# A change to a kernel

A Trainium2 kernel in raw Bass. Each change is traced through the code before it is run; then its result is given, and at the end why.

## The inputs

From the reference program:

~~~python
D_MODEL = 2048
BATCH = 1
SEQ = 256
DEPTH = 2
CHUNK = 64
RET_WIDTH = D_MODEL // 2
RET_HEADS = 4
RET_HEAD_DIM = RET_WIDTH // RET_HEADS
ROPE_BASE = 10000.0
RET_GN_EPS = 1e-5
RWKV_WIDTH = D_MODEL - RET_WIDTH
RWKV_HEAD_DIM = 64
RWKV_HEADS = RWKV_WIDTH // RWKV_HEAD_DIM
RWKV_LN_EPS = 64e-5
DECAY_RANK = _rwkv_lora_rank(1.8, 0.5)
ICLR_RANK = _rwkv_lora_rank(1.8, 0.5)
VRES_RANK = _rwkv_lora_rank(1.3, 0.5)
GATE_RANK = _rwkv_lora_rank(0.6, 0.8)
RET_IN = 4 * RET_WIDTH
RWKV_IN = 3 * RWKV_WIDTH + DECAY_RANK + ICLR_RANK + GATE_RANK
EVEN_IN = RET_IN + RWKV_IN
LRU_WIDTH = D_MODEL
LRU_BLOCK = 256
LRU_BLOCKS = LRU_WIDTH // LRU_BLOCK
CONV_WIDTH = 4
LRU_C = 8.0
D_FF = 4 * D_MODEL
NORM_EPS = 1e-6
N_EVEN = (DEPTH + 1) // 2
N_ODD = DEPTH // 2
kernel_name = 'hybrid_retention_rwkv7_rglru_trunk'
~~~

The reference program's inputs, by name, type and shape:

~~~text
x: float32 [1, 256, 2048]
ev_norm: float32 [1, 2048]
ev_w_in: float32 [1, 2048, 7456]
ev_w_out: float32 [1, 2048, 2048]
rw_mu: float32 [1, 3360]
rw_w0: float32 [1, 1024]
rw_w2: float32 [1, 64, 1024]
rw_a0: float32 [1, 1024]
rw_a2: float32 [1, 64, 1024]
rw_g2: float32 [1, 160, 1024]
rw_k_k: float32 [1, 1024]
rw_k_a: float32 [1, 1024]
rw_r_k: float32 [1, 16, 64]
rw_lnx_w: float32 [1, 1024]
rw_lnx_b: float32 [1, 1024]
rw_v0: float32 [0, 1024]
rw_v1: float32 [0, 1024, 32]
rw_v2: float32 [0, 32, 1024]
od_norm: float32 [1, 2048]
od_w_in: float32 [1, 2048, 4096]
od_conv_w: float32 [1, 4, 2048]
od_conv_b: float32 [1, 2048]
od_gx_w: float32 [1, 8, 256, 256]
od_gx_b: float32 [1, 2048]
od_ga_w: float32 [1, 8, 256, 256]
od_ga_b: float32 [1, 2048]
od_lam: float32 [1, 2048]
od_w_out: float32 [1, 2048, 2048]
ff_norm: float32 [2, 2048]
ff_w1: float32 [2, 2048, 8192]
ff_w2: float32 [2, 8192, 2048]
final_norm: float32 [2048]
~~~

## The kernel

This version passes the check below. Parts that the changes do not touch are left out, as marked.

~~~python
from contextlib import ExitStack
import concourse.bass as bass
from concourse import mybir
ALU = mybir.AluOpType
ACT = mybir.ActivationFunctionType
AX_X = mybir.AxisListType.X
F32 = mybir.dt.float32
F32R = mybir.dt.float32r
P = 128
T = 256
HALVES = T // P
D = 2048
KT = D // P
WIDE = 512
UNITS = 8
KU = KT // UNITS
# ... lines 17 to 19 left out
RET_W = 1024
RET_HEADS = 4
RW_BLOCKS = 8
LEVELS = 6
CONV = 4
SLAB = 212832
LORA_W = 288
# ... lines 27 to 34 left out
COLS = {}
# ... lines 36 to 39 left out
NPAR = sum(n for _, n in COLS.values())
CIDENT, CONES, CLEVEL, CSTRICT, CINCL, CSEG = 0, 128, 256, 256 + 128 * LEVELS, 384 + 128 * LEVELS, 448 + 128 * LEVELS
NCONST = CSEG + 256
def trunk(nc, x_in, params, consts, cossin, rdecay, ev_w_in, ev_w_out, rw_w2, rw_a2, rw_g2, od_w_in, gx_w, ga_w,
          od_w_out, ff_w1, ff_w2, final_norm, out):
    ctx = ExitStack()
    with ctx:
        def sb(name, shape, dt=F32, scope=ctx):
            return scope.enter_context(nc.sbuf_tensor(name, shape, dt))
        sems = {}
        def sem(name):
            if name not in sems:
                sems[name] = ctx.enter_context(nc.semaphore(name))
            return sems[name]
# ... lines 54 to 69 left out
        x = lasting("x", [P, HALVES, D])
        xT_hi = lasting("xT_hi", [P, KT, T], F32R)
        xT_lo = lasting("xT_lo", [P, KT, T], F32R)
        raw = lasting("raw", [P, RING, KU, WIDE])
        w_hi = lasting("w_hi", [P, RING, KU, WIDE], F32R)
        w_lo = lasting("w_lo", [P, RING, KU, WIDE], F32R)
        par = lasting("par", [P, NPAR])
        con = lasting("con", [P, NCONST])
        ssq = lasting("ssq", [P, 4, HALVES])
        rstd = lasting("rstd", [P, HALVES])
        lam = lasting("lam", [P, 6, KT])
        stg = lasting("stg", [P, 2, HALVES, WIDE])
        junk = lasting("junk", [P, WIDE])
        ident = con[:, CIDENT:CIDENT + P]
# ... lines 84 to 90 left out
        ret_tok = early("ret_tok", [P, 8, HALVES, WIDE])
        z = early("z", [P, 3 * RW_BLOCKS, T])
        rw = Region(early.at)
        lora_in = rw("lora_in", [P, 4, T])
        lora_w = rw("lora_w", [P, 3, P])
# ... lines 96 to 110 left out
        table_d = rt("table_d", [P, RET_HEADS, HALVES, T])
        scores = rt("scores", [P, 2, HALVES, T])
        rstat, rmean, rdev = (rw("rstat", [P, HALVES, 6]), rw("rmean", [P, RET_HEADS, HALVES, 2]),
                              rw("rdev", [P, RET_HEADS, HALVES]))
# ... lines 115 to 123 left out
        acc = [ctx.enter_context(nc.psum_tensor(f"acc{i}", [P, WIDE], F32)) for i in range(4)]
        tp = [ctx.enter_context(nc.psum_tensor(f"tp{i}", [P, WIDE], F32)) for i in range(4)]
        def pcol(name, k):
            return par[:, COLS[name][0] + k:COLS[name][0] + k + 1]
        def xT(kt):
            return xT_hi[:, kt, :], xT_lo[:, kt, :]
        def hid(kt):
            a, b = (hidA_hi, hidA_lo) if kt < KT // 2 else (hidB_hi, hidB_lo)
            return a[:, kt % (KT // 2), :], b[:, kt % (KT // 2), :]
# ... lines 133 to 139 stand in the diff
        def wait_count(eng, s, value):
            if not isinstance(value, int) or value > 0:
                eng.wait_ge(s, value)
        def load_unit(sp, n, j, w, row0, col0, wide=WIDE):
            wait_count(sp, lo_ready, 8 * n + j - RING + 1)
            src = w[bass.ds(row0 + j * KU * P, KU * P), bass.ds(col0, wide)].rearrange("(k p) n -> p k n", p=P)
            sp.dma_start(raw[:, j % RING, :, 0:wide], src).then_inc(raw_landed[j % RING], 16)
        def split_hi(act, n, j, wide=WIDE):
            act.wait_ge(raw_landed[j % RING], 16 * (2 * n + j // RING + 1))
            wait_count(act, unit_used, 8 * n + j - RING + 1)
            act.activation(w_hi[:, j % RING, :, 0:wide], raw[:, j % RING, :, 0:wide], ACT.Copy).then_inc(hi_ready, 1)
        def split_lo(dve, n, j, wide=WIDE):
            dve.wait_ge(hi_ready, 8 * n + j + 1)
            dve.tensor_tensor(w_lo[:, j % RING, :, 0:wide], raw[:, j % RING, :, 0:wide],
                              w_hi[:, j % RING, :, 0:wide], ALU.subtract).then_inc(lo_ready, 1)
        def multiply_part(pe, n, part, lhs, bank, wide=WIDE):
# ... lines 156 to 159 left out
            o, tok = acc[2 * bank + h][:, 0:wide], slice(h * P, (h + 1) * P)
# ... lines 161 to 166 left out
        def multiply_unit(pe, n, j, lhs, bank, wide=WIDE):
            for part in range(4 * j, 4 * j + 4):
                multiply_part(pe, n, part, lhs, bank, wide)
        def sp_group(sp, g, w, row0, col0, side=None):
            for j in range(UNITS):
                row = row0 + (D // 2 if j < UNITS // 2 else -(D // 2)) if g.get("swap") else row0
                load_unit(sp, g["n"], j, w, row, col0, g["wide"])
                if side:
                    side("sp", sp, j)
        def pe_group(pe, g, lhs, prev=None, side=None):
            if g["free"]:
                pe.wait_ge(*g["free"])
            for j in range(UNITS):
# ... lines 180 to 183 left out
                elif g["need"] is not None and j in (0, 6):
                    pe.wait_ge(lhs_ready, g["need"][j // 6])
                multiply_unit(pe, g["n"], j, lhs, g["bank"], g["wide"])
                if side:
                    side("pe", pe, j)
        def act_group(act, g, prev=None, side=None):
            for j in range(UNITS):
                split_hi(act, g["n"], j, g["wide"])
# ... lines 192 to 197 left out
        def dve_group(dve, g, prev=None, side=None):
            for j in range(UNITS):
                split_lo(dve, g["n"], j, g["wide"])
# ... lines 201 to 208 left out
        def act_evacuate(act, g):
            if g["post"] in ("square", "z"):
                act.wait_ge(unit_used, 8 * (g["n"] + 1))
                act.wait_ge(rstd_ready, g["norm"])
                wait_count(act, t_done[g["bank"]], g["tused"])
                for h in range(HALVES):
                    last = act.activation(stg[:, g["bank"], h, 0:g["wide"]], acc[2 * g["bank"] + h][:, 0:g["wide"]],
                                          g.get("func", ACT.Relu if g["post"] == "square" else ACT.Copy),
                                          scale=rstd[:, h:h + 1])
                    last.then_inc(stg_written, 1)
        def pool_square(pool, g):
            pool.wait_ge(stg_written, 2 * g["stg"] + 2)
            s = stg[:, g["bank"], :, :]
            pool.tensor_tensor(s, s, s, ALU.mult).then_inc(squared, 1)
        def pe_post(pe, g):
            b = g["bank"]
            if g["post"] == "x":
# ... lines 226 to 232 stand in the diff
            else:
                if g["post"] == "square":
                    pe.wait_ge(squared, g["hid"] + 1)
                else:
                    pe.wait_ge(stg_written, 2 * g["stg"] + 2)
                src = lambda h, c: stg[:, b, h, c * P:min((c + 1) * P, g["wide"])]
            if g["tp"]:
                pe.wait_ge(*g["tp"])
            for c in range(-(-g["wide"] // P)):
                for h in range(HALVES):
                    s = src(h, c)
                    last = nc.tensor.transpose(tp[2 * b + c // 2][0:s.shape[1], (c % 2) * T + h * P:(c % 2) * T + (h + 1) * P],
                                               s, ident)
            last.then_inc(t_done[b], 1)
        def act_after_transpose(act, g):
            b = g["bank"]
# ... lines 249 to 255 stand in the diff
                    act.activation(junk[:, :], x[:, h, g["col"]:g["col"] + WIDE], ACT.Square,
                                   accum_out=ssq[:, g["col"] // WIDE, h:h + 1]).then_inc(ssq_done, 1)
                if g["transposed"]:
                    act.wait_ge(t_done[b], g["tused"] + 1)
                    for c in range(4):
                        kt = g["col"] // P + c
                        act.activation(xT_hi[:, kt, :], tp[2 * b + c // 2][:, (c % 2) * T:(c % 2 + 1) * T], ACT.Copy,
                                       scale=pcol(g["gain"], kt)).then_inc(t_hi, 1)
                if g["col"] == 3 * WIDE and g.get("summed", True):
# ... lines 265 to 271 left out
        def dve_evacuate(dve, g):
            if g["post"] == "x" and not g.get("loaded"):
                dve.wait_ge(unit_used, 8 * (g["n"] + 1))
                for h in range(HALVES):
                    xs = x[:, h, g["col"]:g["col"] + WIDE]
                    last = dve.tensor_tensor(xs, acc[2 * g["bank"] + h][:, :], xs, ALU.add)
                last.then_inc(x_updated, 1)
        def dve_after_transpose(dve, g):
            b = g["bank"]
            if g["post"] == "x":
                if g["transposed"]:
                    for c in range(4):
                        kt = g["col"] // P + c
# ... lines 285 to 288 left out
                if g["col"] == 3 * WIDE and g.get("summed", True):
                    dve.wait_ge(ssq_done, HALVES * (g["xs"] + 1))
# ... lines 291 to 300 left out
            if g["post"] == "z":
                for c in range(-(-g["wide"] // (2 * P))):
                    dve.wait_ge(t_done[b], g["tused"] + 1)
                    g["move"](dve, c, tp[2 * b + c]).then_inc(z_ready, 1)
        def dve_finish_norm(dve, g):
            if g["post"] == "x" and g["col"] == 3 * WIDE and g.get("summed", True):
                dve.wait_ge(std_ready, g["norm"])
                dve.reciprocal(rstd[:, :], rstd[:, :]).then_inc(rstd_ready, 1)
        def step(role, eng, g, w, row0, col0, lhs, prev, side=None):
            if role == "sp":
                sp_group(eng, g, w, row0, col0, side)
            elif role == "pe":
                pe_group(eng, g, lhs, prev, side)
            elif role == "act":
                act_group(eng, g, prev, side)
            elif role == "dve":
                dve_group(eng, g, prev, side)
            elif prev and prev["post"] == "square":
                pool_square(eng, prev)
        def finish(role, eng, prev):
            if role == "pe":
                pe_post(eng, prev)
            elif role == "act":
                act_evacuate(eng, prev)
                act_after_transpose(eng, prev)
            elif role == "dve":
                dve_evacuate(eng, prev)
                dve_after_transpose(eng, prev)
                dve_finish_norm(eng, prev)
            elif role == "pool" and prev["post"] == "square":
                pool_square(eng, prev)
        def load_posts(gain):
            return [dict(post="x", loaded=True, transposed=True, gain=gain, col=k * WIDE, bank=k % 2, wide=WIDE,
                         tused=k // 2, tp=(lhs_ready, 4 * (k - 1)) if k > 1 else None, xu=0, xs=k, thi=4 * k,
                         lhs=4 * k, norm=1) for k in range(4)]
        def residual(c, k, gain, q=0, last=True):
            return dict(n=c["n"] + k, bank=k % 2, post="x", col=k * WIDE, transposed=last and gain is not None, gain=gain,
                        summed=last, wide=WIDE, tused=c["tused"][k % 2] + k // 2, xu=c["xu"] + k, xs=c["xs"] + k,
                        thi=c["thi"] + 4 * k, lhs=c["lhs"] + 4 * k, tp=(lhs_ready, c["lhs"] + 4 * max(k - 1, 0)),
                        norm=c["norm"] + 1)
        def mlp_group(c, q, g, gain):
            n, lhs0 = c["n"] + 8 * q, c["lhs"] + 8 * q
            if g < 4:
                free = (x_updated, c["xu"] + 4 * (q - 1) + g + 3) if g < 2 else (stg_written, 2 * (c["stg"] + 4 * q + g - 1))
                return dict(n=n + g, bank=g % 2, post="square", g=g, wide=WIDE, free=free, need=(c["lhs"] - 4, c["lhs"]),
                            tused=c["tused"][g % 2] + 2 * q + g // 2, stg=c["stg"] + 4 * q + g, hid=c["hid"] + 4 * q + g,
# ... lines 347 to 352 left out
            r["free"] = (stg_written, 2 * (c["stg"] + 4 * q + g - 1)) if k < 2 else (x_updated, at["xu"] + k - 1)
            r["need"] = (lhs0 + 6, lhs0 + 8)
            return r
        def mlp(role, eng, layer, c, prev, gain):
            w1, w2 = ff_w1[layer], ff_w2[layer]
            def part(q, g, prev):
                if g < 4:
                    step(role, eng, mlp_group(c, q, g, gain), w1, 0, q * D + g * WIDE, xT, prev)
                else:
                    step(role, eng, mlp_group(c, q, g, gain), w2, q * D, (g - 4) * WIDE, hid, prev)
            part(0, 0, prev)
            with eng.Fori(0, QUARTERS - 1) as q:
# ... lines 365 to 369 left out
            return mlp_group(c, QUARTERS - 1, 7, gain)
        def after_mlp(c, gain):
            t = 4 if gain else 0
            return dict(n=c["n"] + 32, tused=[v + 8 + t // 2 for v in c["tused"]], stg=c["stg"] + 16, hid=c["hid"] + 16,
                        xu=c["xu"] + 16, xs=c["xs"] + 4, thi=c["thi"] + 32 + 4 * t, lhs=c["lhs"] + 32 + 4 * t,
                        norm=c["norm"] + 1)
# ... lines 376 to 382 stand in the diff
            if c == 0:
                return dve.tensor_copy(z_lora[:, 0:2, :], bank[:, :].rearrange("p (c t) -> p c t", c=2))
            return dve.tensor_copy(z_lora[0:32, 2, :], bank[0:32, 0:T])
        LORA = dict(n=0, bank=0, post="z", wide=LORA_W, free=None, need=(12, 16), tused=2, stg=0, norm=1,
                    tp=(lhs_ready, 16), move=lora_move)
        def rkv(i, odd):
            v = 2 * i + odd
            def move(dve, c, bank):
                return dve.tensor_copy(z[:, bass.ds(4 * v + 2 * c, 2), :], bank[:, :].rearrange("p (c t) -> p c t", c=2))
            return dict(n=1 + v, bank=1 - odd, post="z", wide=WIDE, need=None, stg=1 + v, norm=1, move=move,
# ... lines 393 to 406 stand in the diff
        class Own:
            def __init__(self, eng, name, it=0, per=0):
                self.eng, self.sem, self.base, self.per, self.k = eng, sem(name), it * per, per, 0
            def __call__(self, ins):
                self.k += 1
                ins.then_inc(self.sem, 1)
                self.eng.wait_ge(self.sem, self.base + self.k)
            def end(self):
                assert not self.per or self.k == self.per, self.k
# ... lines 416 to 421 left out
        def over_chunks(col, wide=P):
            return con[:, col:col + wide].rearrange("p (o n) -> p o n", o=1).broadcast_to((P, NCHUNK, wide))
        def pcol_at(name, p):
            return par[:, bass.ds(p + COLS[name][0], 1)]
        def z_at(p, block):
            return z[:, bass.ds(p + block, 1), :].rearrange("p o t -> p (o t)")
        def mix_difference(dve, own, dst, src, rows=P):
            dve.tensor_tensor(dst[0:rows, 1:T], src[0:rows, 0:T - 1], src[0:rows, 1:T], ALU.subtract).then_inc(own, 1)
            dve.tensor_scalar(dst[0:rows, 0:1], src[0:rows, 0:1], -1.0, None, ALU.mult).then_inc(own, 1)
        def rwkv_zero(dve):
            for t in (v_bd, beta_bd, key_bd, kappa_bd):
                dve.memset(t[:, :, :], 0.0).then_inc(sem("rw_zeroed"), 1)
            for t in (lora_in[64:128, 0, :], lora_in[0:64, 1, :], lora_in[32:64, 3, :], lora_in[64:128, 3, :],
                      lora_w[32:64, 2, :], lora_w[64:128, 2, :]):
                dve.memset(t, 0.0).then_inc(sem("rw_zeroed"), 1)
            dve.memset(decay[:, :, 0:1], 1.0).then_inc(sem("rw_zeroed"), 1)
        def load_front_lora(pool, p):
            cols = bass.ds(p * P, P)
            pool.dma_start(lora_w[0:64, 0, :], rw_w2[:, cols]).then_inc(sem("front_lora_landed"), 16)
            pool.dma_start(lora_w[64:128, 0, :], rw_a2[:, cols]).then_inc(sem("front_lora_landed"), 16)
        def load_gate_lora(pool, p):
            cols = bass.ds(p * P, P)
            pool.dma_start(lora_w[:, 1, :], rw_g2[0:P, cols]).then_inc(sem("gate_lora_landed"), 16)
            pool.dma_start(lora_w[0:32, 2, :], rw_g2[P:P + 32, cols]).then_inc(sem("gate_lora_landed"), 16)
        def rwkv_prepare_dve(dve):
            for i, name in enumerate(("w0", "a0")):
# ... lines 448 to 458 stand in the diff
                   .then_inc(sem("lora_mixed"), 1)
        def rwkv_prepare_act(act):
            once(act, "rw_zeroed", 11)
            once(act, "lora_mixed", 3)
            done = sem("lora_inputs")
            act.activation(lora_in[0:64, 0, :], out_t[0:64], ACT.Tanh).then_inc(done, 1)
            act.activation(lora_in[64:128, 1, :], out_t[64:128], ACT.Copy).then_inc(done, 1)
            act.activation(lora_in[:, 2, :], cen_t, ACT.Sigmoid).then_inc(done, 1)
            act.activation(lora_in[0:32, 3, :], csq_t[0:32], ACT.Sigmoid).then_inc(done, 1)
            once(act, "half_bias_ready", 2)
        def dve_front_mix(dve, q):
# ... lines 470 to 477 stand in the diff
            for i, (t, block) in enumerate(((kk_t, K_BLOCK), (b_t, R_BLOCK), (km_t, V_BLOCK))):
                dve.wait_ge(dif, 6 * q + 2 * i + 2)
                dve.scalar_tensor_tensor(z_at(q, block), t, pcol_at("mu", q + block), z_at(q, block), ALU.mult, ALU.add)\
                   .then_inc(sem("mixed"), 1)
        def dve_front_decay(dve, own, q):
            dve.wait_ge(sem("tanh_ready"), 2 * q + 1)
            own(dve.tensor_scalar(thw_t, thw_t, 1.0, None, ALU.add))
            dve.tensor_tensor_scan(sum_t, con[:, CSEG:CSEG + T], thw_t, 0.0, ALU.mult, ALU.add)\
               .then_inc(sem("log_decay_ready"), 1)
            dve.wait_ge(sem("tanh_ready"), 2 * q + 2)
            own(dve.tensor_scalar(iclr_t, iclr_t, 0.5, 0.5, ALU.mult, ALU.add))
        def dve_front_key(dve, own, q):
# ... lines 490 to 498 stand in the diff
            own(dve.scalar_tensor_tensor(kk_t, z_at(q, K_BLOCK), pcol_at("k_k", q), nrm_t, ALU.mult, ALU.mult))
            own(dve.tensor_tensor(b_t, kk_t, iclr_t, ALU.mult))
            own.end()
        def dve_front_keys(dve, q):
            dve.wait_ge(sem("decay_ready"), 2 * q + 2)
            for a, b in HEADS:
                dve.tensor_tensor(beta_bd[a, :, b], chunks(b_t[a]), chunks(em_t[a]), ALU.mult).then_inc(sem("kappa_ready"), 1)
            for a, b in HEADS:
                dve.tensor_tensor(key_bd[a, :, b], chunks(km_t[a]), chunks(em_t[a]), ALU.mult).then_inc(sem("kappa_ready"), 1)
            dve.scalar_tensor_tensor(sq_t, z_at(q, R_BLOCK), pcol_at("r_k", q), km_t, ALU.mult, ALU.mult)\
               .then_inc(sem("bonus_in"), 1)
        def dve_front_kappa(dve, q):
            for a, b in HEADS:
                dve.tensor_tensor(kappa_bd[a, :, b], chunks(kk_t[a]), decay[a, :, 0:CHUNK], ALU.mult).then_inc(sem("kappa_ready"), 1)
        def dve_front_rho(dve, q):
            dve.tensor_tensor(chunks(rho_t), chunks(z_at(q, R_BLOCK)), decay[:, :, 1:CHUNK + 1], ALU.mult)\
               .then_inc(sem("kappa_ready"), 1)
# ... lines 516 to 526 stand in the diff
            act.activation(decay[:, :, 1:CHUNK + 1], chunks(sum_t), ACT.Exp, scale=-DECAY_C / 2).then_inc(sem("decay_ready"), 1)
            act.activation(em_t, sum_t, ACT.Exp, scale=DECAY_C / 2).then_inc(sem("decay_ready"), 1)
        def act_front_root(act, q):
            act.wait_ge(sem("kk_sum_read"), q + 1)
            act.activation(nrm_t, nrm_t, ACT.Sqrt).then_inc(sem("kk_root_ready"), 1)
        def act_front_v(act, q):
            for a, b in HEADS:
                act.activation(v_bd[a, :, b], chunks(z_at(q, V_BLOCK)[a]), ACT.Copy).then_inc(sem("v_ready"), 1)
# ... lines 535 to 551 stand in the diff
            mm(bank[:, 0:T], ones, out_t).then_inc(sem("mean_done"), 1)
        def pe_variance(pe, n, bank=acc[0]):
            pe.wait_ge(sem("gate_lora_landed"), 32 * (n + 1))
            pe.wait_ge(sem("centred_square"), n + 1)
            mm(bank[:, 0:T], ones, csq_t)
            mm(bank[:, T:2 * T], lora_w[:, 1, :], lora_in[:, 2, :], last=False)
            mm(bank[:, T:2 * T], lora_w[:, 2, :], lora_in[:, 3, :], first=False).then_inc(sem("variance_done"), 1)
        def dve_centre(dve, n, bank=acc[0]):
            dve.wait_ge(sem("mean_done"), n + 1)
            dve.scalar_tensor_tensor(cen_t, bank[:, 0:T], -1.0 / CHUNK, out_t, ALU.mult, ALU.add).then_inc(sem("centred"), 1)
        def act_centre_square(act, n):
            act.wait_ge(sem("centred"), n + 1)
            act.activation(csq_t, cen_t, ACT.Square).then_inc(sem("centred_square"), 1)
        def dve_variance(dve, n, bank=acc[0]):
            dve.wait_ge(sem("variance_done"), n + 1)
            dve.tensor_scalar(csq_t, bank[:, 0:T], 1.0 / CHUNK, RW_EPS, ALU.mult, ALU.add).then_inc(sem("variance_ready"), 1)
        def act_deviation(act, n):
            act.wait_ge(sem("variance_ready"), n + 1)
            act.activation(csq_t, csq_t, ACT.Sqrt).then_inc(sem("deviation_ready"), 1)
        def dve_inverse_deviation(dve, own, n):
            dve.wait_ge(sem("deviation_ready"), n + 1)
            own(dve.reciprocal(csq_t, csq_t))
        def dve_affine(dve, own, n):
            own(dve.tensor_tensor(cen_t, cen_t, csq_t, ALU.mult))
            own(dve.tensor_scalar(cen_t, cen_t, pcol_at("lnx_w", n), pcol_at("lnx_b", n), ALU.mult, ALU.add))
        def dve_add_bonus(dve, own, n):
            dve.wait_ge(sem("bonus_ready"), n + 1)
            own(dve.tensor_tensor(cen_t, cen_t, bon_t, ALU.add))
        def dve_gate(dve, own, n, bank=acc[0]):
            dve.tensor_tensor(cen_t, cen_t, bank[:, T:2 * T], ALU.mult).then_inc(sem("gated"), 1)
            own.end()
        def act_result_hi(act, n):
            act.wait_ge(sem("gated"), n + 1)
            act.activation(hidB_hi[:, bass.ds(n, 1), :].rearrange("p o t -> p (o t)"), cen_t, ACT.Copy).then_inc(sem("rw_hi"), 1)
        def dve_result_lo(dve, n):
            dve.wait_ge(sem("rw_hi"), n + 1)
            dve.tensor_tensor(hidB_lo[:, bass.ds(n, 1), :].rearrange("p o t -> p (o t)"), cen_t,
# ... lines 589 to 591 left out
        def rwkv_pool(pool, p, gate, front, turns=None):
# ... lines 593 to 605 left out
            if front:
                pool.wait_ge(sem("lora_done"), p + 2)
                load_front_lora(pool, p + 2)
        def rwkv_dve(dve, p, norm, front):
            g, q = RET_N + p, p + 1
            own = Own(dve, "dve_own", p, 4)
            front_own = Own(dve, "front_own", q, 7)
            norm_own = Own(dve, "norm_own", p - 1, 4)
# ... lines 614 to 628 left out
            dve.wait_ge(sem("tokens_done"), 3 * p + 2)
            dve.tensor_tensor(key_bd[:, :, :], over_chunks(CIDENT), level_a[:, :, :], ALU.subtract).then_inc(sem("inv_start"), 1)
# ... lines 631 to 637 left out
                    dve.wait_ge(sem("tokens_done"), 3 * p + 3)
# ... lines 639 to 664 left out
            for c in range(NCHUNK - 1):
                if c == 0:
                    dve.wait_ge(sem("bonus_done"), p + 1)
                    dve.tensor_tensor(bon_t, acc[0][:, 0:T], z_at(p, V_BLOCK), ALU.mult).then_inc(sem("bonus_ready"), 1)
# ... lines 669 to 692 left out
        def rwkv_act(act, p, norm, front):
            g, q = RET_N + p, p + 1
            act.wait_ge(sem("tokens_done"), 3 * p + 1)
# ... lines 696 to 702 left out
            act.wait_ge(sem("tokens_done"), 3 * p + 2)
# ... lines 704 to 706 left out
            act.wait_ge(sem("tokens_done"), 3 * p + 3)
            act.activation(beta_tok[:, :, :], in_chunks(tp[3][:, :]), ACT.Copy, scale=-1.0).then_inc(sem("tokens_ready"), 1)
# ... lines 709 to 743 left out
            act.activation(out_t, tp[1][:, 0:T], ACT.Copy).then_inc(sem("out_copied"), 1)
            act.wait_ge(unit_used, 8 * (g + 1))
            for h in range(HALVES):
                act.activation(ret_tok[:, bass.ds(p, 1), h, :].rearrange("p o n -> p (o n)"), acc[2 + h][:, :], ACT.Copy,
                               scale=rstd[:, h:h + 1]).then_inc(stg_written, 1)
            if front:
                split_hi(act, g + 1, 1)
        def more(pe, p, parts, m):
            due = min(32, parts[0] + m)
            for part in range(parts[1], due):
                multiply_part(pe, RET_N + p, part, xT, 1)
            parts[:] = due, max(due, parts[1])
        def rwkv_pe(pe, p, norm, front, parts):
# ... lines 757 to 759 left out
            last.then_inc(sem("tokens_done"), 1)
# ... lines 761 to 770 left out
            pe.wait_ge(stg_written, 2 * (RET_STG + p))
# ... lines 772 to 775 left out
            last.then_inc(sem("tokens_done"), 1)
            if norm:
                pe_variance(pe, p - 1)
            more(pe, p, parts, 2)
            pe.wait_ge(sem("seen_ready"), 3 * p + 3)
            for c in range(NCHUNK):
                last = nc.tensor.transpose(tp[3][:, c * P:(c + 1) * P], beta_bd[:, c, :], ident)
            last.then_inc(sem("tokens_done"), 1)
            more(pe, p, parts, 2)
            pe.wait_ge(sem("inv_start"), p + 1)
            for c in range(NCHUNK):
                last = nc.tensor.transpose(tp[1][:, c * P:(c + 1) * P], key_bd[:, c, :], ident)
            last.then_inc(sem("inv_t_done"), 1)
            if front:
                pe_front_lora(pe, p + 1)
            pe.wait_ge(sem("tokens_ready"), 3 * p + 2)
            for l in range(1, LEVELS):
                more(pe, p, parts, 1)
                pe.wait_ge(sem("level_ready"), 5 * p + l)
                pe.wait_ge(sem("inv_t_ready"), LEVELS * p + l)
                for c in range(NCHUNK):
                    last = mm(tp[2][:, c * P:(c + 1) * P], level_a[:, c, :], inv_t[:, c, :])
                last.then_inc(sem("y_done"), 1)
                more(pe, p, parts, 2)
# ... lines 800 to 802 left out
                for c in range(NCHUNK):
                    last = mm(tp[1][:, c * P:(c + 1) * P], key_bd[:, c, :], beta_bd[:, c, :])
                last.then_inc(sem("inv_t_done"), 1)
                if l < LEVELS - 1:
                    for c in range(NCHUNK):
                        last = mm(tp[0][:, c * P:(c + 1) * P], beta_bd[:, c, :], key_bd[:, c, :])
                    last.then_inc(sem("inv_done"), 1)
                if l == 3 and front:
                    pe_front_sum(pe, p + 1)
            pe.wait_ge(sem("tokens_ready"), 3 * p + 3)
            for c in range(NCHUNK):
                s, v = state[:, c % 2, :], v_tok[:, c, :]
                if c:
                    pe.wait_ge(sem("state_ready"), 3 * p + c)
                    mm(tp[2][:, 0:P], kappa_bd[:, c, :], s, last=False)
                mm(tp[2][:, 0:P], seen_v[:, c, :], v, first=(c == 0)).then_inc(sem("rhs_done"), 1)
                if c == 0:
                    if front:
                        pe.wait_ge(sem("kk_sum_read"), p + 2)
                    else:
                        pe.wait_ge(sem("gated"), p)
                    mm(acc[0][:, 0:T], ones, sq_t).then_inc(sem("bonus_done"), 1)
                more(pe, p, parts, 1)
# ... lines 826 to 828 left out
                mm(tp[3][:, 0:P], inv_t[:, c, :], rhs_u[:, :]).then_inc(sem("u_done"), 1)
                more(pe, p, parts, 1)
                pe.wait_ge(sem("u_ready"), NCHUNK * p + c + 1)
                if c < NCHUNK - 1:
                    mm(tp[0][:, 0:P], key_tok[:, c, :], v, last=False)
                    mm(tp[0][:, 0:P], beta_tok[:, c, :], u_bd[:, :], first=False).then_inc(sem("state_done"), 1)
                y = tp[1][:, c * CHUNK:(c + 1) * CHUNK]
                if c:
                    mm(y, s, chunks(rho_t)[:, c, :], last=False)
                mm(y, v, seen_y[:, 1, c, :], first=(c == 0), last=False)
# ... lines 839 to 845 stand in the diff
                    for j in range(UNITS):
# ... lines 847 to 852 stand in the diff
                load_front_lora(eng, 1)
                rwkv_pool(eng, 0, False, True)
                with eng.Fori(1, 4) as p:
                    rwkv_pool(eng, p, True, True)
                load_cos_sin(eng)
# ... lines 858 to 872 stand in the diff
                rwkv_dve(eng, 0, False, True)
                with eng.Fori(1, LAST) as p:
# ... lines 875 to 901 stand in the diff
                rwkv_pe(eng, LAST, True, False, [0, 0])
        def ret_view(kind, h, half=None, part=None):
            group, c0 = 2 * kind + h // 2, (h % 2) * 2 * P + (part or 0) * P
            c1 = c0 + (2 * P if part is None else P)
            return ret_tok[:, group, :, c0:c1] if half is None else ret_tok[:, group, half, c0:c1]
        ret_cos, ret_sin = z[:, V_BLOCK:V_BLOCK + 2, 0:P], z[:, V_BLOCK:V_BLOCK + 2, P:2 * P]
        rot_a, rot_b = (z[:, V_BLOCK + i, :].rearrange("p (h n) -> p h n", h=HALVES) for i in (2, 3))
# ... lines 909 to 912 left out
        def rotate_step(pool, item, i):
            t1, t2 = (ret_view(item % 2, item // 2, part=part) for part in range(2))
            products, rotated = sem("rotation_products"), sem("rotated")
            if item == 0 and i == 0:
                once(pool, "bonus_ready", 4)
                once(pool, "stg_written", 2 * (RET_STG + 4))
# ... lines 919 to 928 left out
        RET_DONE = 2 * (RET_STG + 8)
# ... lines 930 to 932 left out
        SCORE_BANKS = (acc[3], acc[2], acc[3], acc[2])
        Y_BANKS = (acc[2], acc[3], tp[2], tp[3])
        def y_ret(h, half=None):
            return qT[:, 2 * h:2 * h + 2, :] if half is None else qT[:, 2 * h + half, :]
        def retention(role, eng, g, w):
            n = g["n"]
            if role == "sp":
                sp_group(eng, g, w, 0, 0)
            elif role == "pool":
# ... lines 942 to 949 left out
            elif role == "dve":
                def mask(h):
# ... lines 952 to 955 left out
                    eng.tensor_tensor(scores[:, h % 2, :, :], SCORE_BANKS[h][:, :].rearrange("p (m n) -> p m n", m=HALVES),
                                      table_d[:, h, :, :], ALU.mult).then_inc(sem("scores_ready"), 1)
                def stats(h):
                    once(eng, "ret_out_done", h + 1)
                    for i in range(HALVES):
                        eng.bn_stats(rstat[:, i, :], OUT_BANKS[h][:, i * T:(i + 1) * T]).then_inc(sem("ret_stats"), 1)
                    once(eng, "ret_stats", 4 * h + 2)
                    for i in range(HALVES):
# ... lines 964 to 1038 left out
            elif role == "pe":
# ... lines 1040 to 1063 left out
                parts = [0]
# ... lines 1065 to 1117 left out
        def out_projection(role, eng, c, w, gain, free, tp_first, need, prev=None, side=None):
# ... lines 1119 to 1151 left out
        def prepare_lambda(role, eng):
            src = par[:, COLS["lam"][0]:COLS["lam"][0] + KT]
# ... lines 1154 to 1170 left out
            else:
                once(eng, "lambda_own", 2)
                eng.activation(e, a, ACT.Exp, scale=-1.0).then_inc(sem("lambda_exp"), 1)
# ... lines 1174 to 1231 left out
        def odd_decays(act, k):
            once(act, "bx_ready", k + 1)
            for t, func, name in ((conv, ACT.Exp, "decays_ready"), (gate_t, ACT.Tanh, "tangents_ready")):
                for kt in range(4 * k, 4 * k + 4):
                    act.activation(t[:, kt, :], gate_a[:, kt, :], func, scale=lam[:, 5, kt:kt + 1]).then_inc(sem(name), 1)
        def odd_roots(act, k):
            once(act, "root_in", k + 1)
            act.activation(quad(gate_t, k), quad(gate_t, k), ACT.Sqrt, scale=-1.0).then_inc(sem("roots_ready"), 1)
# ... lines 1240 to 1265 left out
        def odd_side(v):
            def side(role, eng, j):
                if role == "dve":
# ... lines 1269 to 1271 left out
                    if v <= 5 and j in (0, 1, 3, 4):
                        once(eng, "z_ready", ODD_Z + 2 * (v - 1))
# ... lines 1274 to 1282 left out
                elif role == "act":
# ... lines 1284 to 1296 left out
                elif role == "pe":
                    if 3 <= v <= 6 and j in (1, 4):
                        odd_gates_pe(eng, v, 2 * (v - 3) + j // 4)
                elif role == "sp":
# ... lines 1301 to 1306 left out
        C_MLP1 = dict(n=C_ODD["n"] + 12, tused=[t + 6 for t in C_ODD["tused"]], stg=C_ODD["stg"] + 8, hid=C_ODD["hid"],
# ... lines 1308 to 1310 left out
        def odd_layer(role, eng, prev):
# ... lines 1312 to 1316 left out
            return out_projection(role, eng, C_ODD_OUT, od_w_out, "ff_norm1",
                                  free=lambda k: (stg_written, 2 * (ODD_STG + 7 + k)), tp_first=(z_ready, ODD_Z + 16),
                                  need=lambda pe, j: once(pe, "odd_split", j // 2 + 1), prev=prev, side=odd_side(8))
        tables_landed = sem("tables_landed")
        out_ready, out_stored = sem("out_ready"), sem("out_stored")
        gain_landed = sem("gain_landed")
        gain_row = stg[:, :, :, :].rearrange("p a h n -> p (a h n)")
        def program(role, eng):
# ... lines 1325 to 1332 stand in the diff
            prev = mlp(role, eng, 1, C_MLP1, prev, None)
            finish(role, eng, prev)
# ... lines 1335 to 1344 stand in the diff
            sp.wait_ge(t_done[1], C_END["tused"][1])
            sp.dma_start(gain_row, final_norm.rearrange("(a n) -> a n", a=1).broadcast_to((P, D))).then_inc(gain_landed, 16)
            for k in range(4):
                for h in range(HALVES):
                    sp.wait_ge(out_ready, HALVES * k + h + 1)
                    sp.dma_start(out[h * P:(h + 1) * P, k * WIDE:(k + 1) * WIDE],
                                 x[:, h, k * WIDE:(k + 1) * WIDE]).then_inc(out_stored, 16)
            sp.wait_ge(out_stored, 16 * 4 * HALVES)
# ... lines 1353 to 1356 left out
        def _(act):
            act.wait_ge(tables_landed, 32)
# ... lines 1359 to 1361 left out
        def _(dve):
            rwkv_zero(dve)
            dve.wait_ge(tables_landed, 32)
# ... lines 1365 to 1368 left out
            for k in range(4):
                for h in range(HALVES):
                    xs = x[:, h, k * WIDE:(k + 1) * WIDE]
                    dve.scalar_tensor_tensor(xs, xs, rstd[:, h:h + 1], gain_row[:, k * WIDE:(k + 1) * WIDE],
                                             ALU.mult, ALU.mult).then_inc(out_ready, 1)
        @block.tensor
        def _(pe):
            pe.wait_ge(tables_landed, 32)
# ... lines 1377 to 1401 left out
def kernel(**inputs):
# ... lines 1403 to 1414 left out
    params = np.ascontiguousarray(np.concatenate([blocks(table[k], n) for k, (_, n) in COLS.items()], axis=1))
# ... lines 1416 to 1429 left out
~~~

## The check

Each version is built for the chip and then run in the instruction-level simulator with its race detector on. The run must end, and the outputs must be finite and agree with the reference within bounds. A version can fail by a data race, a semaphore race, a deadlock, NaN or inf, wrong values, a read of memory that it has not written, or a refusal by the build. The simulator fills memory that was never written with NaN and refuses most reads of bytes that still belong to an earlier tile.

## Change 1, to the kernel above

~~~diff
--- before.py
+++ after.py
@@ -133,7 +133,8 @@
         raw_landed = [sem(f"raw_landed{i}") for i in range(RING)]
         hi_ready, lo_ready, unit_used = sem("hi_ready"), sem("lo_ready"), sem("unit_used")
         t_done = [sem("t_done0"), sem("t_done1")]
-        x_landed, x_updated, ssq_done = sem("x_landed"), sem("x_updated"), sem("ssq_done")
+        x_landed = [sem(f"x_landed{k}") for k in range(4)]
+        x_updated, ssq_done = sem("x_updated"), sem("ssq_done")
         stg_written, squared, t_hi, lhs_ready, z_ready = (sem("stg_written"), sem("squared"), sem("t_hi"),
                                                          sem("lhs_ready"), sem("z_ready"))
         var_ready, std_ready, rstd_ready = sem("var_ready"), sem("std_ready"), sem("rstd_ready")
@@ -226,7 +227,7 @@
                 if not g["transposed"]:
                     return
                 if g.get("loaded"):
-                    pe.wait_ge(x_landed, 32)
+                    pe.wait_ge(x_landed[g["col"] // WIDE], 16)
                 else:
                     pe.wait_ge(x_updated, g["xu"] + 1)
                 src = lambda h, c: x[:, h, g["col"] + c * P:g["col"] + (c + 1) * P]
@@ -249,7 +250,7 @@
             if g["post"] == "x" and g.get("summed", True):
                 for h in range(HALVES):
                     if g.get("loaded"):
-                        act.wait_ge(x_landed, 32)
+                        act.wait_ge(x_landed[g["col"] // WIDE], 16)
                     else:
                         act.wait_ge(x_updated, g["xu"] + 1)
                     wait_count(act, ssq_done, HALVES * g["xs"] + h)
@@ -376,7 +377,7 @@
         z_lora = extra
         def tile(t, i):
             return t[:, i // 4, (i // 2) % 2, (i % 2) * T:(i % 2 + 1) * T]
-        out_t, cen_t, csq_t, kk_t, b_t, km_t, sq_t, nrm_t = (tile(stg, i) for i in range(8))
+        out_t, cen_t, csq_t, sq_t, kk_t, b_t, km_t, nrm_t = (tile(stg, i) for i in range(8))
         rho_t, em_t = junk[:, 0:T], junk[:, T:2 * T]
         thw_t, sum_t, iclr_t, bon_t = (extra[:, i, :] for i in range(4))
         def lora_move(dve, c, bank):
@@ -393,14 +394,6 @@
                         free=None if isinstance(v, int) and v == 0 else (stg_written, 2 * v), tused=2 + odd + i,
                         tp=(z_ready, 2 * v + 2))
         RET_IN = 4 * RET_W
-        def even_in(role, eng, prev):
-            step(role, eng, LORA, ev_w_in, 0, RET_IN + 3 * RET_W, xT, prev)
-            step(role, eng, rkv(0, 0), ev_w_in, 0, RET_IN, xT, LORA)
-            with eng.Fori(0, 2) as i:
-                step(role, eng, rkv(i, 1), ev_w_in, 0, RET_IN + (2 * i + 1) * WIDE, xT, rkv(i, 0))
-                step(role, eng, rkv(i + 1, 0), ev_w_in, 0, RET_IN + (2 * i + 2) * WIDE, xT, rkv(i, 1))
-            step(role, eng, rkv(2, 1), ev_w_in, 0, RET_IN + 5 * WIDE, xT, rkv(2, 0))
-            finish(role, eng, rkv(2, 1))
         RET_N, RET_STG = 7, 7
         def once(eng, name, count):
             eng.wait_ge(sem(name), count)
@@ -448,11 +441,11 @@
                 c0 = COLS[name][0]
                 dve.tensor_scalar(half_bias[:, i, :], par[:, c0:c0 + RW_BLOCKS], 0.5, None, ALU.mult)\
                    .then_inc(sem("half_bias_ready"), 1)
-            once(dve, "z_ready", 14)
+            once(dve, "z_ready", 2)
             rows = (P, P, 32)
-            for i, (dst, n) in enumerate(zip((kk_t, b_t, km_t), rows)):
+            for i, (dst, n) in enumerate(zip((rho_t, em_t, bon_t), rows)):
                 mix_difference(dve, sem("lora_difference"), dst, z_lora[:, i, :], n)
-            for i, (dst, dif, n) in enumerate(zip((out_t, cen_t, csq_t), (kk_t, b_t, km_t), rows)):
+            for i, (dst, dif, n) in enumerate(zip((out_t, cen_t, csq_t), (rho_t, em_t, bon_t), rows)):
                 once(dve, "lora_difference", 2 * i + 2)
                 mu = par[0:n, COLS["mu"][0] + 24 + i:COLS["mu"][0] + 25 + i]
                 dve.scalar_tensor_tensor(dst[0:n], dif[0:n], mu, z_lora[0:n, i, :], ALU.mult, ALU.add)\
@@ -470,8 +463,6 @@
             if not isinstance(q, int) or q:
                 dve.wait_ge(sem("kappa_ready"), 7 * q)
                 dve.wait_ge(sem("bonus_in"), q)
-            else:
-                once(dve, "lora_mixed", 3)
             dif = sem("difference")
             for t, block in ((kk_t, K_BLOCK), (b_t, R_BLOCK), (km_t, V_BLOCK)):
                 mix_difference(dve, dif, t, z_at(q, block))
@@ -490,9 +481,9 @@
             dve.wait_ge(sem("mixed"), 3 * q + 3)
             own(dve.tensor_scalar(km_t, iclr_t, -1.0, pcol_at("k_a", q), ALU.add, ALU.mult))
             own(dve.scalar_tensor_tensor(km_t, km_t, 1.0, z_at(q, K_BLOCK), ALU.add, ALU.mult))
-        def dve_front_sum(dve, q):
+        def dve_front_sum(dve, q, bank=acc[0]):
             dve.wait_ge(sem("kk_sum_done"), q + 1)
-            dve.tensor_scalar(nrm_t, acc[0][:, 0:T], 1e-24, None, ALU.max).then_inc(sem("kk_sum_read"), 1)
+            dve.tensor_scalar(nrm_t, bank[:, 0:T], 1e-24, None, ALU.max).then_inc(sem("kk_sum_read"), 1)
         def dve_front_kk(dve, own, q):
             dve.wait_ge(sem("kk_root_ready"), q + 1)
             own(dve.reciprocal(nrm_t, nrm_t))
@@ -516,11 +507,11 @@
         def act_front_square(act, q):
             act.wait_ge(sem("mixed"), 3 * q + 3)
             act.activation(b_t, z_at(q, K_BLOCK), ACT.Square, scale=pcol_at("k_k", q)).then_inc(sem("kk_square"), 1)
-        def act_front_tanh(act, q):
+        def act_front_tanh(act, q, bank=acc[1]):
             act.wait_ge(sem("lora_done"), q + 1)
-            act.activation(thw_t, acc[1][:, 0:T], ACT.Tanh, scale=0.5,
+            act.activation(thw_t, bank[:, 0:T], ACT.Tanh, scale=0.5,
                            bias=half_bias[:, 0, bass.ds(q, 1)]).then_inc(sem("tanh_ready"), 1)
-            act.activation(iclr_t, acc[1][:, T:2 * T], ACT.Tanh, scale=0.5,
+            act.activation(iclr_t, bank[:, T:2 * T], ACT.Tanh, scale=0.5,
                            bias=half_bias[:, 1, bass.ds(q, 1)]).then_inc(sem("tanh_ready"), 1)
         def act_front_exp(act, q):
             act.wait_ge(sem("log_decay_ready"), q + 1)
@@ -535,17 +526,17 @@
         def mm(out, lhsT, rhs, first=True, last=True):
             return nc.tensor.matmul(out, lhsT, rhs, start=first, stop=last)
         ones = con[:, CONES:CONES + P]
-        def pe_front_lora(pe, q):
+        def pe_front_lora(pe, q, bank=acc[1]):
             pe.wait_ge(sem("front_lora_landed"), 32 * (q + 1))
             if not isinstance(q, int) or q:
                 pe.wait_ge(sem("tanh_ready"), 2 * q)
-            mm(acc[1][:, 0:T], lora_w[:, 0, :], lora_in[:, 0, :])
-            mm(acc[1][:, T:2 * T], lora_w[:, 0, :], lora_in[:, 1, :]).then_inc(sem("lora_done"), 1)
-        def pe_front_sum(pe, q):
+            mm(bank[:, 0:T], lora_w[:, 0, :], lora_in[:, 0, :])
+            mm(bank[:, T:2 * T], lora_w[:, 0, :], lora_in[:, 1, :]).then_inc(sem("lora_done"), 1)
+        def pe_front_sum(pe, q, bank=acc[0]):
             if not isinstance(q, int) or q > 1:
                 pe.wait_ge(sem("gated"), q - 1)
             pe.wait_ge(sem("kk_square"), q + 1)
-            mm(acc[0][:, 0:T], ones, b_t).then_inc(sem("kk_sum_done"), 1)
+            mm(bank[:, 0:T], ones, b_t).then_inc(sem("kk_sum_done"), 1)
         def pe_mean(pe, n, bank=acc[0]):
             pe.wait_ge(sem("bonus_ready"), n + 1)
             pe.wait_ge(sem("out_copied"), n + 1)
@@ -839,7 +830,58 @@
                 last = mm(y, u_bd[:, :], seen_y[:, 0, c, :], first=False)
             last.then_inc(sem("out_done"), 1)
             more(pe, p, parts, 32)
-        def rwkv(role, eng):
+        def first_front(role, eng, j):
+            if role == "dve":
+                if j == 0:
+                    once(eng, "masks_landed", 16)
+                    rwkv_prepare_dve(eng)
+                if j == 5:
+                    once(eng, "z_ready", 12)
+                    dve_front_mix(eng, 0)
+                if j == 7:
+                    own = Own(eng, "front_own", 0, 7)
+                    dve_front_sum(eng, 0, acc[2])
+                    dve_front_decay(eng, own, 0)
+                    dve_front_key(eng, own, 0)
+                    dve_front_kk(eng, own, 0)
+            elif role == "act":
+                if j == 3:
+                    rwkv_prepare_act(eng)
+                if j == 6:
+                    act_front_square(eng, 0)
+                    act_front_v(eng, 0)
+                if j == 7:
+                    act_front_tanh(eng, 0, acc[3])
+                    act_front_exp(eng, 0)
+                    act_front_root(eng, 0)
+            elif role == "pe":
+                if j == 6:
+                    once(eng, "masks_landed", 16)
+                    once(eng, "lora_inputs", 4)
+                    eng.wait_ge(stg_written, 12)
+                    pe_front_sum(eng, 0, acc[2])
+                    pe_front_lora(eng, 0, acc[3])
+        def even_in(role, eng, prev, parts):
+            step(role, eng, LORA, ev_w_in, 0, RET_IN + 3 * RET_W, xT, prev)
+            if role == "sp":
+                eng.dma_start(con[:, P:], consts[:, P:]).then_inc(sem("masks_landed"), 16)
+            step(role, eng, rkv(0, 0), ev_w_in, 0, RET_IN, xT, LORA)
+            with eng.Fori(0, 2) as i:
+                step(role, eng, rkv(i, 1), ev_w_in, 0, RET_IN + (2 * i + 1) * WIDE, xT, rkv(i, 0))
+                step(role, eng, rkv(i + 1, 0), ev_w_in, 0, RET_IN + (2 * i + 2) * WIDE, xT, rkv(i, 1))
+            step(role, eng, rkv(2, 1), ev_w_in, 0, RET_IN + 5 * WIDE, xT, rkv(2, 0), first_front)
+            for j in range(2):
+                if role == "act":
+                    split_hi(eng, RET_N, j)
+                elif role == "dve":
+                    split_lo(eng, RET_N, j)
+            if role == "pe":
+                eng.wait_ge(sem("tanh_ready"), 2)
+                more(eng, 0, parts, 4)
+            finish(role, eng, rkv(2, 1))
+            if role == "pe":
+                more(eng, 0, parts, 4)
+        def rwkv(role, eng, parts):
             LAST = RW_BLOCKS - 1
             if role == "sp":
                 with eng.Fori(0, RW_BLOCKS) as p:
@@ -847,6 +889,7 @@
                         load_unit(eng, RET_N + p, j, ev_w_in, 0, p * WIDE)
             elif role == "pool":
                 once(eng, "rw_zeroed", 11)
+                once(eng, "masks_landed", 16)
                 load_front_lora(eng, 0)
                 load_gate_lora(eng, 0)
                 once(eng, "lora_done", 1)
@@ -858,15 +901,7 @@
                 for p in range(4, RW_BLOCKS):
                     rwkv_pool(eng, p, True, p < LAST - 1, turns=2 * (p - 4))
             elif role == "dve":
-                for j in range(2):
-                    split_lo(eng, RET_N, j)
-                rwkv_prepare_dve(eng)
-                dve_front_mix(eng, 0)
-                own = Own(eng, "front_own", 0, 7)
-                dve_front_sum(eng, 0)
-                dve_front_decay(eng, own, 0)
-                dve_front_key(eng, own, 0)
-                dve_front_kk(eng, own, 0)
+                once(eng, "z_ready", 14)
                 dve_front_keys(eng, 0)
                 dve_front_kappa(eng, 0)
                 dve_front_rho(eng, 0)
@@ -875,27 +910,13 @@
                     rwkv_dve(eng, p, True, True)
                 rwkv_dve(eng, LAST, True, False)
             elif role == "act":
-                for j in range(2):
-                    split_hi(eng, RET_N, j)
-                rwkv_prepare_act(eng)
-                act_front_square(eng, 0)
-                act_front_v(eng, 0)
-                act_front_tanh(eng, 0)
-                act_front_exp(eng, 0)
-                act_front_root(eng, 0)
                 rwkv_act(eng, 0, False, True)
                 with eng.Fori(1, LAST) as p:
                     rwkv_act(eng, p, True, True)
                 rwkv_act(eng, LAST, True, False)
             elif role == "pe":
-                parts = [0, 0]
-                eng.wait_ge(stg_written, 2 * RET_STG)
-                more(eng, 0, parts, 4)
-                eng.wait_ge(sem("lora_inputs"), 4)
-                pe_front_sum(eng, 0)
-                pe_front_lora(eng, 0)
-                more(eng, 0, parts, 4)
                 parts[0] = 0
+                once(eng, "z_ready", 14)
                 rwkv_pe(eng, 0, False, True, parts)
                 with eng.Fori(1, LAST) as p:
                     rwkv_pe(eng, p, True, True, [0, 0])
@@ -1325,8 +1346,9 @@
             posts = load_posts("ev_norm")
             for p in posts[:-1]:
                 finish(role, eng, p)
-            even_in(role, eng, posts[-1])
-            rwkv(role, eng)
+            parts = [0, 0]
+            even_in(role, eng, posts[-1], parts)
+            rwkv(role, eng, parts)
             prev = even_projection(role, eng)
             prev = mlp(role, eng, 0, C_MLP0, prev, "od_norm")
             prev = odd_layer(role, eng, prev)
@@ -1335,10 +1357,12 @@
         block = ctx.enter_context(nc.Block())
         @block.sync
         def _(sp):
-            for dst, src in ((con[:, :], consts), (par[:, :], params)):
-                sp.dma_start(dst, src).then_inc(tables_landed, 16)
-            for h in range(HALVES):
-                sp.dma_start(x[:, h, :], x_in[h * P:(h + 1) * P, :]).then_inc(x_landed, 16)
+            sp.dma_start(ident, consts[:, CIDENT:CIDENT + P]).then_inc(tables_landed, 16)
+            for k in range(4):
+                sp.dma_start(x[:, :, k * WIDE:(k + 1) * WIDE],
+                             x_in[:, k * WIDE:(k + 1) * WIDE].rearrange("(h p) n -> p h n", p=P)).then_inc(x_landed[k], 16)
+                if k == 0:
+                    sp.dma_start(par[:, :], params).then_inc(tables_landed, 16)
             program("sp", sp)
             sp.wait_ge(squared, C_END["hid"])
             sp.wait_ge(t_done[0], C_END["tused"][0])
~~~

### Trace

1. Hunks in order.
- `x_landed` becomes four semaphores, each waited at 16, on PE and ACT.
- The stg tiles are renumbered: out, cen, csq, sq are 0 to 3 (bank 0); kk, b, km, nrm are 4 to 7 (bank 1).
- The old `even_in` goes.
- The LoRA mix waits `z_ready` 2 and takes its differences in rho_t, em_t (junk) and bon_t (extra 3).
- The `lora_mixed` wait leaves `dve_front_mix`.
- Front helpers gain a `bank` argument.
- `first_front` puts the first front inside group rkv(2,1), on acc[2] and acc[3].
- `even_in` also splits units 0 and 1 of group 7 and issues part of its matmuls.
- `rwkv` loses those prologues and gains waits on `z_ready` 14 and `masks_landed`.
- SP loads ident, then x by columns with par after column block 0; the rest of con comes after LORA's loads.

2. x loads. Destination `x[:, :, k*WIDE:(k+1)*WIDE]` is [128, 2, 512] and the source view is p h n, the same shape, with partitions in dim 0. One DMA increments each `x_landed[k]`, so 16 means all landed, as the Trainium skill's DMA page states. PE and ACT index by `g["col"] // WIDE`, 0 to 3. ACT reads all four for `ssq_done`, and DVE waits on `ssq_done`, which orders its later additions into x. Closed.

3. Tables. `tables_landed` still gets two DMAs, and the printed waits ask for 32, the whole sum. Who reads con beyond ident before `masks_landed`? PE uses `ones` after `once(eng, "masks_landed", 16)` at j 6; the DVE scan reads CSEG at j 7 after its wait at j 0; Pool waits before its work in `rwkv`. ACT's printed code reads no mask. SP issues the mask DMA after LORA's loads, which depend on nothing from `first_front`, so that wait ends.

4. Counts. LORA is 288 wide: ceil(288/256) = 2 moves, so `z_ready` is 2. Group v raises it to 2v+4: v=4 (rkv(2,0)) gives 12, v=5 gives 14. V block 0 is block 16, moved by v=4. The mix of q=0 needs blocks 0, 8 and 16, all covered by 12. R and K come from v=0 and v=2.

5. LoRA mix at DVE j 0 of rkv(2,1). out_t, cen_t and csq_t lie in stg bank 0. Could PE still transpose rkv(1,1) from there? DVE moved that group during the previous step after `dve.wait_ge(t_done[b], g["tused"] + 1)`, so those reads are over. junk was last written by the load-phase Square, which DVE passed through `ssq_done`. z_lora holds extra 0 to 2 and bon_t is extra 3: no overlap. ACT's later writes to thw_t, iclr_t, sum_t's neighbours and em_t follow `once(act, "lora_mixed", 3)`.

6. First mix at j 5. kk_t, b_t and km_t are in bank 1, which PE reads for rkv(2,0). `once(eng, "z_ready", 12)` implies t_done[1], so the write is safe. Does DVE perform that move before its own j 5 wait? Lines 201 to 208 are left out, so the position is not visible; LORA's `need` of lhs 16 at unit 6 shows post work comes mid-group. It is not counted as a fault. The removed `lora_mixed` wait guarded kk_t, b_t and km_t as lora differences; they no longer hold those.

7. Progress at j 6. ACT waits `mixed` 3 from DVE j 5. PE, after unit 6, waits `lora_inputs` 4 (ACT j 3), `stg_written` 12, then `kk_square` 1 and `front_lora_landed` 32. rkv(2,0) has stg 5, so 2*5+2 = 12: acc[2] and acc[3] are evacuated. Pool loads after `rw_zeroed` and masks, and its `step` does no work here. ACT split 7 needs `unit_used` 52, met by unit 3 of n=6. RING is 4 by the raw_landed formula. No cycle.

8. j 7. PE's sum goes to acc[2] and lora to acc[3], while the group itself uses acc[0] and acc[1]: separate banks. DVE: sum, then decay on `tanh_ready` 1. ACT: tanh, exp on `log_decay_ready`, root on `kk_sum_read`. DVE sends each of these before waiting on the next ACT result. Own count is 2 in decay, 2 in key, 3 in kk: 7, as `Own(eng, "front_own", 0, 7)` asserts.

9. Reuse of acc[2]. PE waits only `tanh_ready` 2, then `more` starts writing acc[2] for group 7. tanh_ready covers ACT's acc[3] reads, not DVE's `tensor_scalar(nrm_t, bank...)`. Is the DVE read ordered? Group 7 unit 0 needs w_lo, written by `split_lo(eng, RET_N, 0)`, which sits on DVE after the whole front chain, including `kk_root_ready`; that wait depends on `kk_sum_read` 1. A wait on `lo_ready` 57 therefore covers it. The wait line inside multiply_part (156 to 159) is not printed, but the w_lo operand requires it unless the kernel already raced. Every part uses one half with both splits as far as visible, so the suspicion has no printed failure.

10. Extra splits: `split_hi(7,0)` needs unit_used 53 and `(7,1)` needs 54; PE reaches both before its j 6 side ends. SP's group 7 loads depend on `lo_ready` from earlier units. PE's first `more(4)` needs lo 57, which DVE gives before `finish`.

11. finish of rkv(2,1). ACT writes stg bank 0 (out, cen, csq, sq) after unit_used 56. Its reads of out_t, cen_t and csq_t were complete: PE waited `lora_inputs` 4 before `lora_done`, and ACT's tanh waited that. Live kk, b, km and nrm are in bank 1, untouched. sq_t is written only in `dve_front_keys`, after `z_ready` 14, hence after PE's transposes of bank 0. That is what the renumbering is for.

12. PE's parts go [4,4], [8,8], then `parts[0] = 0`, as before. `once(eng, "z_ready", 14)` frees tp[0] and tp[1] before rwkv_pe. acc[0] and acc[1] are next used after `pe.wait_ge(stg_written, 2 * (RET_STG + p))` = 14, the evacuation of rkv(2,1). The removed early wait on 14 is not needed for bank 1, covered by 12.

13. v_bd is written by ACT at j 6 after `rw_zeroed` 11; decay at j 7, likewise after it. New operands are existing instruction forms on ACT, DVE and PE, and no tile grows.

14. Weighing: no printed line leads to a failure. The riskiest new access is PE's matmul into acc[2] after the DVE sum; `split_lo(eng, RET_N, j)` behind the front on DVE closes it through lo_ready. Remaining doubt rests on the unseen position of the group posts and the unseen waits. The forecast is a pass.

Verdict before the run: it passes the check (chance of passing: 79 in 100).

### Result

The version passed the check.

## Why change 1 passed

A near version failed with a data race:

~~~text
PsumBankConflict: PSUM bank conflict (core 0): DVE READ(tp0) and the earlier PE WRITE(tp0) both use PSUM bank 4, partitions 0-31, and nothing orders them: the earlier instruction is PE instruction #789 and engine DVE is only synchronized with PE instructions through #785.
Prior Instruction I-8471 :  PE Matmult out=[dt.float32@tp0_set+384:[[512, 128], [1, 128]]] in=[dt.float32@con_56_set:[[1472, 128], [1, 128]], dt.float32@v_bd_71_set+384:[[512, 128], [1, 128]]] start_tensor_calc=True stop_tensor_calc=True is_transpose=True tile_size=(128, 128) tile_position=(0, 0)  update:S[tokens_done]++1
[cut]
~~~

From that version to this one:

~~~diff
--- before.py
+++ after.py
@@ -878,6 +878,8 @@
             if role == "pe":
                 eng.wait_ge(sem("tanh_ready"), 2)
-                more(eng, 0, parts, 8)
+                more(eng, 0, parts, 4)
             finish(role, eng, rkv(2, 1))
+            if role == "pe":
+                more(eng, 0, parts, 4)
         def rwkv(role, eng, parts):
             LAST = RW_BLOCKS - 1
@@ -915,4 +917,5 @@
             elif role == "pe":
                 parts[0] = 0
+                once(eng, "z_ready", 14)
                 rwkv_pe(eng, 0, False, True, parts)
                 with eng.Fori(1, LAST) as p:
~~~

The easiest place to break is the hand-over of tp[0] and tp[1] on PE. Group rkv(2,1) has bank 0, so PE transposes it into those banks and DVE moves it out, raising `z_ready` to 14. `rwkv_pe` then transposes v_bd into tp[0].

Before the change, PE waited for `lora_inputs` 4. That followed ACT's `lora_mixed` wait, which followed DVE's `once(dve, "z_ready", 14)`. The LoRA mix now waits only for 2, and v_bd is filled at ACT's j 6, so neither implies that the last move is over. The added `once(eng, "z_ready", 14)` before `rwkv_pe(eng, 0, ...)` supplies the order.

The near version lacks that line. Its message names a PE transpose of v_bd into tp0, with `tokens_done`, against a DVE read of tp0 that nothing orders. The DVE instruction is not printed; it is likely the rkv(2,1) move. The rule comes from the message, and the Trainium skill's PSUM page gives the same one: two engines on one bank and quadrant need ordering.

The other difference moves four parts of `more` behind `finish`. These write acc[2] or acc[3], not tp[0], and what they need from DVE is `split_lo(eng, RET_N, 1)`, which DVE issues before the rkv(2,1) move in its `finish`, so that move does not repair this conflict. No run separates the two edits.

On a chip. No chip run of this version is shown, and a pass in the simulator leaves that open.

The trace in hindsight. The forecast was right. Step 12 decided it: `once(eng, "z_ready", 14)` frees tp[0] and tp[1] before `rwkv_pe`, the very line whose absence the near version shows. Step 14 ranked the acc[2] hand-over as riskier; its closing through `lo_ready` 57 holds if the unseen wait in `multiply_part` is there. The counts 12, 14, 52, 53, 54, 56 and 57 and the seven Own calls recount correctly. Steps 5, 6 and 9 rested partly on left-out lines: where the group posts sit, and the wait in `multiply_part`. The pass settles those doubts for the simulator only.

To carry over. When early work is moved ahead of a group's last evacuation and its wait is lowered (here `z_ready` 14 to 2), check which later PSUM writes on PE relied on that wait through other engines, and that each still comes behind a wait, direct or through other engines, which implies that the evacuation is over.
